# A change to a kernel

A Trainium2 kernel in raw Bass. Each change is traced through the code before it is run; then its result is given, and at the end why.

## The inputs

From the reference program:

~~~python
D_MODEL = 1024
BATCH = 1
SEQ = 256
DEPTH = 2
CHUNK = 64
N_META = 16
N_PAD = CHUNK - N_META
N_MIXERS = 2
RMS_EPS = 1e-6
L2_EPS = 1e-6
GDN_QK_HEADS = 8
GDN_V_HEADS = 16
GDN_HEAD_DIM = 128
GDN_CONV = 4
GDN_KEY_DIM = GDN_QK_HEADS * GDN_HEAD_DIM
GDN_VAL_DIM = GDN_V_HEADS * GDN_HEAD_DIM
GDN_QKV_DIM = 2 * GDN_KEY_DIM + GDN_VAL_DIM
GDN_IN = GDN_QKV_DIM + GDN_VAL_DIM + 2 * GDN_V_HEADS
ML_HEADS = 4
ML_QK_DIM = 128
ML_V_DIM = 256
ML_GATE_CAP = 15.0
ML_QK_TOT = ML_HEADS * ML_QK_DIM
ML_V_TOT = ML_HEADS * ML_V_DIM
ML_IN = 2 * ML_QK_TOT + 2 * ML_V_TOT + 2 * ML_HEADS
FFN_DIM = 2816
FFN_CONV = 3
N_GDN_LAYERS = (DEPTH + 1) // 2
N_ML_LAYERS = DEPTH // 2
DEPTH_2 = 1
MEM_LEN = 256
CHUNK_2 = 128
SG_GROUPS = 8
SG_GROUP_DIM = 64
SG_WIDTH = SG_GROUPS * SG_GROUP_DIM
MLA_HEADS = 8
MLA_NOPE = 64
MLA_ROPE = 32
MLA_V = 64
MLA_QK = MLA_NOPE + MLA_ROPE
MLA_Q_RANK = 384
MLA_KV_RANK = 256
MLA_WIDTH = MLA_HEADS * MLA_V
MEM_HEADS = 4
MEM_HEAD_DIM = 128
N_BRANCH = 3
def setup_inputs(seed=0):
    out = dict(first_inputs(seed))
    for name, value in second_inputs(seed + 1).items():
        if name != "x":
            out[name + "_2"] = value
    return out
def setup_inputs(seed=0):
    import zlib
    import numpy as np
    out = dict(_drawn_inputs(seed))
    spreads = {}
    factors = {'ffn_conv_b': 4.093,
     'ffn1_norm_2': 5.904,
     'mix_norm_2': 5.487,
     'b_gate_2': 8.0,
     'sg_ln_g_2': 22.352,
     'sg_ln_b_2': 47.763,
     'sg_b_2': 3.609,
     'mla_cq_norm_2': 8.0,
     'mla_ckv_norm_2': 8.0,
     'mla_q_norm_2': 8.0,
     'mla_k_norm_2': 8.0,
     'mem_norm_2': 8.0,
     'mem_q_norm_2': 8.0,
     'mem_k_norm_2': 8.0,
     'ffn2_norm_2': 6.057}
    for name, (base, spread) in spreads.items():
        noise = np.random.default_rng([zlib.crc32(name.encode()), seed]).standard_normal(out[name].shape)
        drawn = base * np.exp(spread * noise) if base else spread * noise
        out[name] = __import__('jax').numpy.asarray(drawn.astype(out[name].dtype))
    for name, factor in factors.items():
        out[name] = (out[name] * factor).astype(out[name].dtype)
    return out
~~~

## The kernel

This version passes the check below. Parts that the changes do not touch are left out, as marked.

~~~python
from contextlib import ExitStack
import numpy as np
import concourse.bass as bass
from concourse import mybir
F32 = mybir.dt.float32
F32R = mybir.dt.float32r
I32 = mybir.dt.int32
ALU = mybir.AluOpType
ACT = mybir.ActivationFunctionType
AX_X = mybir.AxisListType.X
P = 128
D = 1024
DB = D // P
SEQ = 256
META = 16
T = META + SEQ
TILES = [(0, META), (META, P), (META + P, P)]
HQ, HV = 8, 16
FF = 2816
FB = FF // P
ML_H = 4
MLA_H, NOPE, ROPE, QK = 8, 64, 32, 96
MEM_H = 4
# ... lines 24 to 29 left out
SLOTS = 4
SLOT = 2048
SPLIT_SLOTS = 2
WORK = 23100
BANKS = 4
PHASES = [
    ("gdn_ba", 1, 1, 1, 8, False), ("gdn_qkv", 16, 2, 1, 16, True), ("gdn_z", 8, 2, 1, 16, True), ("gdn_out", 8, 1, 1, 16, True),
# ... lines 37 to 46 stand in the diff
class Phase:
    def __init__(self, name, slabs, parts, per_product, blocks, split):
        self.name, self.slabs, self.parts, self.per_product, self.blocks, self.split = name, slabs, parts, per_product, blocks, split
        self.products = slabs * parts // per_product
        self.turn = SLOTS * per_product if parts < BANKS and per_product > 1 else SLOTS
# ... lines 52 to 54 left out
        ph = Phase(*args)
        ph.slab0, ph.product0, ph.part0, ph.word0 = slab, product, part, word
# ... lines 57 to 60 left out
        ph.end = product
        out[ph.name] = ph
    return out, slab, word
PLAN, SLABS, STREAM_WORDS = plan()
# ... lines 65 to 68 left out
    ph = SLAB_OF[n]
# ... lines 70 to 72 left out
    at = 0
# ... lines 74 to 91 left out
    def sem(self, name):
        if name not in self.sems:
            self.sems[name] = self.make_sem(name)
        return self.sems[name]
    def begin(self, name):
        self.pos[name] = 0
    def inc(self, ins, name, step=None):
        self.pos[name] = self.pos.get(name, 0) + 1
        if step is not None:
            key = (name, step)
            assert self.seen.get(key, self.pos[name]) == self.pos[name], key
            self.seen[key] = self.pos[name]
        self.seen[name] = max(self.seen.get(name, 0), self.pos[name])
        return ins.then_inc(self.sem(name), 1)
    def value(self, name, step, turn=0):
        per = self.counts.get(name, 1)
        at = per if step == "last" else self.counts.get((name, step), 1)
# ... lines 109 to 111 left out
    def at(self, name, step="last", turn=0):
        return self.sem(name), self.value(name, step, turn)
    def own(self, eng, name, turn=0):
# ... lines 115 to 117 left out
def program(nc, x_t, meta_t, mem_t, positions, stream, consts, params, sg_w_t, sg_bias, out_t, counts):
    with ExitStack() as ctx:
# ... lines 120 to 124 left out
        S = Steps(make_sem, counts)
        def sb(name, shape, dt=F32):
            return ctx.enter_context(nc.sbuf_tensor(name, shape, dt))
        ring = sb("ring", [P, SLOTS, SLOT])
# ... lines 129 to 132 left out
        Cn = sb("consts_sb", [P, N_CONST])
        Pm = sb("params_sb", [P, N_PARAM])
        hs = sb("hs", [P, DB, T])
        a = sb("a", [P, DB, T])
        mix = sb("mix", [P, DB, T])
        sq = sb("sq", [P, DB, T])
        rs = sb("rs", [P, 2, T])
# ... lines 140 to 142 left out
        ps = [ctx.enter_context(nc.psum_tensor(f"bank{i}", [P, 512], F32))[:, :] for i in range(8)]
        def cn(name, lo=0, n=None):
            at, size = CONST_COLS[name]
            return Cn[:, at + lo:at + lo + (size if n is None else n)]
# ... lines 147 to 149 left out
        def area(at, *shape, of=None):
            n = int(np.prod(shape))
            v = (work if of is None else of)[:, at:at + n]
            if len(shape) == 2:
                v = v.rearrange("p (a b) -> p a b", b=shape[1])
            if len(shape) == 3:
                v = v.rearrange("p (a b c) -> p a b c", b=shape[1], c=shape[2])
            return v
        ident, ones = cn("ident"), cn("ones")
        weights_in = [S.sem(f"weights_in{i}") for i in range(SLOTS)]
# ... lines 160 to 166 stand in the diff
                self.u = j if per_turn == 0 else i * per_turn + j
                self.at = j * size
                self.more = 0 if per_turn == 0 else i * (per_turn * size * ph.per_product)
                self.more4 = 0 if per_turn == 0 else i * (per_turn * size // BANKS)
            def ready(self, eng, m=0):
                eng.wait_ge(product_done, self.more + (self.ph.part0 + (self.at + m + 1) * self.ph.per_product))
            def bank(self, m=0):
                return ps[(self.ph.product0 + self.at + m) % BANKS]
            def free(self, ins, m=0):
                return ins.then_inc(bank_free[(self.ph.product0 + self.at + m) % BANKS], 1)
            def was_read(self, eng, m=0, before=0):
                b = self.ph.product0 + self.at + m - before
                eng.wait_ge(bank_free[b % BANKS], self.more4 + (b // BANKS + 2))
        hi_done, lo_done = S.sem("hi_done"), S.sem("lo_done")
        prepared = {"hi": 0, "lo": 0}
        def split_slab(eng, which, s, ph=None, i=None):
# ... lines 183 to 199 left out
        def each_product(eng, name, size, body, table=None, turns=None, split=None, late=None, lag=0):
# ... lines 201 to 247 left out
        def stream_pe(pe, name, x, n):
            ph = PLAN[name]
            kb = ph.blocks // ph.parts
            def slab(j, i, looped):
                nslab = ph.slab0 + j
                if ph.split:
                    done = SPLIT_AT[nslab] + 1
                    slot = (done - 1) % SPLIT_SLOTS
                    pe.wait_ge(lo_done, i * ph.turn + done if looped else done)
                else:
                    arrived = 16 * (nslab // SLOTS + 1)
                    pe.wait_ge(weights_in[nslab % SLOTS], i * (4 * ph.turn) + arrived if looped else arrived)
                for m in range(ph.parts):
                    part = j * ph.parts + m
                    b = ph.product0 + part // ph.per_product
                    free = b // BANKS + 1
                    begins, ends = part % ph.per_product == 0, part % ph.per_product == ph.per_product - 1
                    if begins:
                        pe.wait_ge(bank_free[b % BANKS], i * (ph.turn * ph.parts // ph.per_product // BANKS) + free if looped else free)
                    out = ps[b % BANKS][:, 0:n]
                    for k in range(kb):
                        at = (m * kb + k) * P
                        first, last = begins and k == 0, ends and k == kb - 1
                        kx = part % ph.per_product * kb + k
                        if ph.split:
                            hi, lo = x(m, kx)
                            pe.matmul(out, w_hi[:, slot, at:at + P], hi, start=first, stop=False)
                            pe.matmul(out, w_hi[:, slot, at:at + P], lo, start=False, stop=False)
                            mm = pe.matmul(out, w_lo[:, slot, at:at + P], hi, start=False, stop=last)
                        else:
                            mm = pe.matmul(out, ring[:, nslab % SLOTS, at:at + P], x(m, kx), start=first, stop=last)
                    mm.then_inc(product_done, 1)
            turns, done = ph.slabs // ph.turn, 0
            if turns >= 2:
                with pe.Fori(0, turns) as i:
                    for j in range(ph.turn):
                        slab(j, i, True)
                done = turns * ph.turn
            for j in range(done, ph.slabs):
                slab(j, 0, False)
        A_HI, A_LO = (area(at, DB, T, of=work_r) for at in (WORK - 2 * DB * T, WORK - DB * T))
        STEPS = 8
        def split_act(act, use, src, hi, blocks, n, ready=None):
            S.begin("x_hi")
            per = blocks // STEPS
            for i in range(STEPS):
                if ready is not None:
                    ready(per * i + per - 1)
                k = slice(per * i, per * i + per)
                S.inc(act.activation(hi[:, k, 0:n], src[:, k, 0:n], ACT.Copy), "x_hi", i)
        def split_dve(dve, use, src, hi, lo, blocks, n):
            S.begin("x_lo")
            per = blocks // STEPS
            for i in range(STEPS):
                k = slice(per * i, per * i + per)
                dve.wait_ge(*S.at("x_hi", i, use))
                S.inc(dve.tensor_tensor(lo[:, k, 0:n], src[:, k, 0:n], hi[:, k, 0:n].bitcast(F32), ALU.subtract), "x_lo", i)
        def split_input(pe, hi, lo, n, arrive=None):
# ... lines 306 to 310 left out
                return hi[:, k, 0:n], lo[:, k, 0:n]
# ... lines 312 to 318 stand in the diff
            S.inc(act.activation(sq[:, k, 0:n], src, ACT.Square), f"{kind}_act", f"sq{k}")
        def norm_act(act, use, src, blocks, n, width, ready=None, kind="norm"):
            if src is not None:
                for k in range(blocks):
                    if ready is not None:
                        ready(k)
# ... lines 325 to 336 stand in the diff
            dve.wait_ge(*S.at(f"{kind}_act", "rms", use))
            S.inc(dve.reciprocal(rs[:, 0, 0:n], rs[:, 1, 0:n]), f"{kind}_dve", "rstd")
            dve.wait_ge(*S.at(f"{kind}_dve", "rstd", use))
            if add is not None:
                S.begin("norm_add")
            for k in range(blocks + 1):
                if k < blocks:
                    S.inc(dve.scalar_tensor_tensor(out=dst(k), in0=src(k), scalar=gain(k), in1=rs[:, 0, 0:n],
                                                   op0=ALU.mult, op1=ALU.mult), f"{kind}_dve", f"k{k}")
                if add is not None and k >= 1:
                    dve.wait_ge(*S.at(f"{kind}_dve", f"k{k - 1}", use))
                    S.inc(dve.tensor_tensor(add[1](k - 1), add[1](k - 1), dst(k - 1), ALU.add), "norm_add", k - 1)
        rrow = sb("rrow", [HV, 2, T])
        def rown_act(act, use, squares, n, rows, scale, eps):
            S.begin("rown_act")
            for src, dst in squares:
# ... lines 353 to 359 stand in the diff
            S.inc(dve.reciprocal(rrow[0:rows, 0, 0:n], rrow[0:rows, 1, 0:n]), "rown_dve", "rows")
        def rown_pe(pe, use, sqr, blocks, per_row, n, rows):
            S.begin("rown_pe")
            if use == 3:
                pe.wait_ge(*S.at("mla_act", "ksq"))
            else:
                pe.wait_ge(S.sem("rown_squares"), (1, 2, 3, 3, 5)[use])
# ... lines 367 to 373 stand in the diff
        raw_c = area(8704, 4, T + 3)
        conv_y = area(8704 + 4 * (T + 3), 4, T)
        rows_at = 8704 + 8 * T + 12
        R_BETA, R_G, R_EG, R_EGL, R_NBEG, R_X, R_Y, R_A, R_Z = range(9)
        row = [work[0:HV, rows_at + i * T:rows_at + (i + 1) * T] for i in range(9)]
# ... lines 379 to 381 left out
        bc = area(8704, 16, T)
# ... lines 383 to 398 left out
        bc0 = area(2048, 64, META, of=spare)
# ... lines 400 to 427 left out
        scratch = nc.dram_tensor("rows_scratch", (64, T), F32, kind="Internal").ap()
# ... lines 429 to 433 left out
        def on_all(ap_tensor, offset, *dims):
            return bass.AP(ap_tensor.tensor, offset, [[0, P], *[list(d) for d in dims]])
        PSA, PSB, PSC, PSD = ps[4], ps[5], ps[6], ps[7]
# ... lines 437 to 482 left out
        def cols_dve(dve):
            dve.wait_ge(*S.at("rows_pe"))
            for c, (t0, n) in enumerate(TILES):
                src = PSB[0:n, c * 64:c * 64 + 64].rearrange("p (a b) -> p a b", b=HV)
                S.inc(dve.tensor_copy(colv[0:n, c, :, :], src[:, 0:3, :]), "cols_dve")
                S.inc(dve.tensor_copy(colb[0:n, c, :], src[:, 3, :]), "cols_dve")
        CONV_AHEAD = 4
        at, n = PARAM_COLS["gdn_conv"]
        gdn_taps = Pm[:, at:at + n].rearrange("p (b t) -> p b t", t=4)
        def qkv_act(act):
# ... lines 493 to 515 left out
        def bank(c, i):
            return ps[4 * (c % 2) + i]
# ... lines 518 to 523 left out
        def down(v, n):
            return v.unsqueeze(2).broadcast_to([v.shape[0], v.shape[1], n])
# ... lines 526 to 537 stand in the diff
                else:
                    pool.wait_ge(*S.at("first_pe", f"Y{l - 1}"))
                inc(pool.tensor_tensor(c0["Am"], c0["A0T"], over(lvl[0:META, l, 0:META], HV), ALU.mult), f"Am{l}")
# ... lines 541 to 547 stand in the diff
            own()
            inc(dve.tensor_tensor(c0["dec"], c0["dec"], down(colv[0:META, 0, 1, :], META), ALU.subtract), "diff")
# ... lines 550 to 575 left out
                inc(dve.tensor_copy(St0[:, 4 * b:4 * b + 4, :], tile4(ps[b])), "S" if b else None)
# ... lines 577 to 592 left out
                inc(act.activation(St0[:, 4 * b:4 * b + 4, :], tile4(ps[b]), ACT.Copy), "S" if b == 3 else None)
        def first_pe(pe):
# ... lines 595 to 631 left out
            for h in range(HV):
                mm = pe.matmul(ps[6][:, h * META:(h + 1) * META], vb0[0:META, h, :], c0["attn"][:, h, :], start=True, stop=True)
            inc(mm, "o")
# ... lines 635 to 648 stand in the diff
        def ahead_diff(dve, t):
# ... lines 650 to 671 left out
        def group_pool(pool, g, last):
# ... lines 673 to 681 left out
            for l in range(2, L1):
                for c in CHUNKS:
                    pool.wait_ge(*S.at("scan_pe", f"Y{c}.{l - 1}", g))
                    on_level(c, l)
# ... lines 686 to 692 stand in the diff
            inc = lambda ins, step=None: S.inc(ins, "scan_dve", step)
# ... lines 694 to 697 left out
            half = lambda v, i: tile4(v)[:, 2 * i:2 * i + 2, :]
# ... lines 699 to 739 left out
            inc(dve.tensor_tensor(St2, St2, tile4(bank(1, 3)), ALU.add), "S")
# ... lines 741 to 1096 left out
        def ml_norm_pool(pool):
            pool.wait_ge(*S.at("rown_dve", "rows", 2))
            pool.dma_start(scr_h, rrow[0:ML_H, 0, :]).then_inc(S.sem("ml_norm_out"), 16)
            pool.wait_ge(S.sem("ml_norm_out"), 16)
            pool.dma_start(mbc, on_all(scr_h, 0, (T, ML_H), (1, T))).then_inc(S.sem("ml_norm_in"), 16)
        def ml_gate_dve(dve):
            S.inc(dve.tensor_tensor(mlT[:, 16:24, :], hT, mlT[:, 16:24, :], ALU.mult), "mlg_dve")
        def ml_norm_dve(dve):
            dve.wait_ge(S.sem("ml_norm_in"), 16)
            S.own(dve, "mlg_dve")
            for k in range(8):
# ... lines 1108 to 1151 stand in the diff
                un.was_read(act, 1, before=8)
                un.free(act.activation(sg2[un.j % 4], un.bank()[:, 0:SEQ], ACT.Silu))
            each_product(act, name, 2, body, ACT.Silu, split="hi")
        def up_dve(dve, name):
            def body(un):
                un.ready(dve, 1)
                un.was_read(dve, 0)
                dve.wait_ge(*S.at("hid_pool", turn=un.u + (FB if name == "up3" else 0)))
                un.free(dve.tensor_tensor(h2_new[:, un.j % 4, :], un.bank(1)[:, 0:SEQ], sg2[un.j % 4], ALU.mult), 1)
            each_product(dve, name, 2, body, split="lo")
        def up_pool2(pool, name):
            def body(un):
                turn = un.u + (FB if name == "up3" else 0) + 4
# ... lines 1165 to 1184 left out
        def phase_read(eng, name, upto=None):
            ph = PLAN[name]
            total = ph.products if upto is None else upto
            for j in range(max(0, total - 4), total):
                Unit(ph, 1, j, 0, 0).was_read(eng)
# ... lines 1190 to 1193 left out
        qmT = area(u_at + 3072, MEM_H, SEQ)
        ckvT = area(u_at + 4096, 2, SEQ)
        gat = area(u_at + 4608, 24, SEQ)
        br_at = u_at + 4608 + 6144
# ... lines 1198 to 1202 left out
        def in_act(act):
            for name, fn, dst in (("in_uv", ACT.Gelu, lambda j: (uT if j < 4 else vT)[:, j % 4, :]),
                                  ("in_cq_kr", ACT.Copy, lambda j: cqT[:, j, :]),
                                  ("in_qm", ACT.Copy, lambda j: qmT[:, j, :]),
# ... lines 1207 to 1212 stand in the diff
        Wsg = area(0, 8, P)
# ... lines 1214 to 1290 left out
        sq_k = sq2[:, 0:2048].rearrange("p (a b) -> p a b", b=SEQ)
# ... lines 1292 to 1326 left out
        def mla_in_pe(pe):
# ... lines 1328 to 1331 left out
            pe.wait_ge(weights_in[slot], 16 * (MV.slab0 // SLOTS + 1))
            for m in range(2):
                b = MV.product0 + m
                pe.wait_ge(bank_free[b % BANKS], b // BANKS + 1)
                for k in range(2):
                    mm = pe.matmul(ps[b % BANKS][:, :], ckvn[:, k, m * P:(m + 1) * P], ring[:, slot, k * 512:(k + 1) * 512],
# ... lines 1338 to 1343 stand in the diff
                    pe.wait_ge(*S.at("rown_act", "root", 3))
                if i >= 2:
                    pe.wait_ge(*S.at("mla_dve", f"rope{i - 2}"))
# ... lines 1347 to 1371 left out
        def mla_rope_dve(dve):
# ... lines 1373 to 1377 left out
            for i in range(8):
# ... lines 1379 to 1382 left out
                inc(dve.tensor_tensor(x, x, both(trig[0:QK, 3, :]), ALU.mult))
# ... lines 1384 to 1389 stand in the diff
            pool.wait_ge(*S.at("rown_dve", "rows", 3))
            pool.dma_start(scr_q, rrow[:, 0, 0:SEQ]).then_inc(S.sem("mla_rows_out"), 16)
# ... lines 1392 to 1399 stand in the diff
                for x, gain, off in ((qmT, "mq_norm", 0), (kmem, "mk_norm", 4)):
                    S.inc(dve.scalar_tensor_tensor(out=x[:, h, :], in0=x[:, h, :], scalar=pm(gain), in1=sq_q[:, off + h, :],
                                                   op0=ALU.mult, op1=ALU.mult), "memq_dve")
# ... lines 1403 to 1408 stand in the diff
        def attention(eng, engine, kind):
            causal = kind == "mla"
            H = MLA_H if causal else MEM_H
            scale = (QK if causal else P) ** -0.5
            rows = QK if causal else P
            inc = lambda ins, step=None: S.inc(ins, f"{kind}att_{engine}", step)
            wait = lambda other, step: eng.wait_ge(*S.at(f"{kind}att_{other}", step))
# ... lines 1416 to 1424 left out
            if engine == "pe":
                def scores(h):
                    if h >= 2:
                        wait(*(("dve", f"read{h - 2}") if causal else ("act", f"e{h - 2}")))
# ... lines 1429 to 1431 left out
                scores(0)
# ... lines 1433 to 1438 stand in the diff
                    for i in range(2):
# ... lines 1440 to 1479 left out
            if engine == "act":
# ... lines 1481 to 1490 left out
                for h in range(H + 1):
                    if h < H:
                        st = soft[:, h % 2]
                        wait("dve", f"n{h}")
                        for i, (lo, hi) in enumerate(part):
                            src = prob[h % 2] if causal else ps[4 + h % 2]
                            inc(eng.activation(prob[h % 2][:, lo:hi], src[:, lo:hi], ACT.Exp, bias=st[:, 1, i:i + 1], scale=scale,
# ... lines 1498 to 1503 stand in the diff
            def body(un):
# ... lines 1505 to 1522 left out
        H1 = lambda k: hs[:, k, :]
        A1 = lambda k: a[:, k, :]
        M1 = lambda k: mix[:, k, :]
        H2 = lambda k: h2[:, k, :]
        A2 = lambda k: a[:, k, 0:SEQ]
        gain = lambda name, base=0: (lambda k: pm(name, base + k))
# ... lines 1529 to 1534 stand in the diff
            for n, ph in enumerate(SLAB_OF):
                size = ph.blocks * P
                if n - SLOTS in SPLIT_AT:
                    sp.wait_ge(lo_done, SPLIT_AT[n - SLOTS] + 1)
                elif n >= SLOTS:
                    sp.wait_ge(product_done, done_value(n - SLOTS))
                sp.dma_start(ring[:, n % SLOTS, 0:size],
                             stream[word:word + P * size].rearrange("(p c) -> p c", p=P)).then_inc(weights_in[n % SLOTS], 16)
                word += P * size
            phase_read(sp, "down3")
            sp.dma_start(out_t.rearrange("(k p) t -> p k t", p=P), h2).then_inc(S.sem("out_stored"), 16)
# ... lines 1546 to 1553 stand in the diff
            ml_pool(pool)
# ... lines 1555 to 1562 left out
            memq_pool(pool)
# ... lines 1564 to 1573 stand in the diff
            qkv_act(act)
            act.wait_ge(*S.at("qkv_act", turn=31 + CONV_AHEAD))
# ... lines 1576 to 1584 left out
            for layer in range(2):
                if layer:
# ... lines 1587 to 1593 left out
                    split_act(act, 5, hT, ML_HI, 8, T, ready=lambda k: act.wait_ge(*S.at("mln_dve", k)))
                    evac_mix_act(act, "ml_out", 5)
                norm_act(act, 1 + 4 * layer, None, 8, T, D)
                norm_act(act, 2 + 4 * layer, H1, 8, T, D, ready=lambda k: act.wait_ge(*S.at("norm_add", k, 2 * layer)))
                act.wait_ge(*S.at("ffn_zero", turn=layer))
                split_act(act, 3 + 3 * layer, a, A_HI, 8, T, ready=normed(act, 2 + 4 * layer))
# ... lines 1600 to 1614 stand in the diff
            norm_act(act, 0, lambda k: ckvT[:, k, :], 2, SEQ, 256, kind="ckv")
# ... lines 1616 to 1628 stand in the diff
        def _(dve):
            for i in range(BANKS):
                dve.memset(rs[:, 0, 4 * i:4 * i + 4], 0.0).then_inc(bank_free[i], 1)
            dve.memset(raw_c[:, :, 0:3], 0.0).then_inc(S.sem("qkv_dve"), CONV_AHEAD * 3)
            dve.memset(rs[:, 0, 16:20], 0.0).then_inc(S.sem("qkv_act"), CONV_AHEAD)
            dve.memset(rs[:, 0, 20:24], 0.0).then_inc(S.sem("up_dve"), 2 * 4)
            dve.memset(rs[:, 0, 32:36], 0.0).then_inc(S.sem("gate_dve"), 4 * 2)
            dve.memset(rs[:, 0, 36:40], 0.0).then_inc(S.sem("hid_pool"), 4 * 2)
            dve.memset(rs[:, 0, 24:28], 0.0).then_inc(S.sem("up_act"), 2)
            dve.memset(rs[:, 0, 28:32], 0.0).then_inc(S.sem("up_pool"), 2 * 3)
            for i in range(BANKS):
                dve.wait_ge(bank_free[i], 1)
            dve.wait_ge(S.sem("up_pool"), 6)
            dve.wait_ge(S.sem("qkv_act"), CONV_AHEAD)
# ... lines 1643 to 1645 left out
            dve.wait_ge(S.sem("up_dve"), 8)
# ... lines 1647 to 1653 stand in the diff
            rows_dve(dve)
# ... lines 1655 to 1665 left out
            for layer in range(2):
# ... lines 1667 to 1685 left out
                conv_up_dve(dve, layer)
# ... lines 1687 to 1703 stand in the diff
            norm_dve(dve, 0, SEQ, lambda k: cqT[:, k, :], gain("cq_norm"), lambda k: cqn[:, k, :], 3, kind="cq")
# ... lines 1705 to 1707 left out
            mla_in_dve(dve)
# ... lines 1709 to 1721 stand in the diff
        @block.tensor
        def _(pe):
            from_a = lambda m, k: a[:, k, :]
            a_parts = lambda use, n: split_input(pe, A_HI, A_LO, n, by_step(pe, use))
            norm_pe(pe, 0, 8, T)
            pe.wait_ge(*S.at("norm_dve", "k7", 0))
            stream_pe(pe, "gdn_ba", from_a, T)
            stream_pe(pe, "gdn_qkv", a_parts(0, T), T)
# ... lines 1730 to 1736 left out
            for layer in range(2):
# ... lines 1738 to 1748 left out
                norm_pe(pe, 2 + 4 * layer, 8, T)
# ... lines 1750 to 1763 stand in the diff
            norm_pe(pe, 0, 3, SEQ, kind="cq")
# ... lines 1765 to 1767 left out
            pe.wait_ge(*S.at("mla_dve", "heads"))
# ... lines 1769 to 1775 stand in the diff
            pe.wait_ge(*S.at("mematt_act", "o3"))
# ... lines 1777 to 1783 stand in the diff
def stream_layout(w):
    parts = []
    def cat(columns_, kb, per_slab):
        blocks = np.stack([c.reshape(kb, P, P) for c in columns_])
        m = blocks.shape[0]
        blocks = blocks.reshape(m // per_slab, per_slab * kb, P, P).transpose(0, 2, 1, 3)
        parts.append(np.ascontiguousarray(blocks).reshape(-1))
    def split(x):
        return [x[:, i:i + P] for i in range(0, x.shape[1], P)]
    def pad(x, places):
        out = np.zeros((x.shape[0], P), x.dtype)
        for at, src in places:
# ... lines 1796 to 1799 left out
        cat([b for pair in zip(g, u) for b in pair], DB, 2)
# ... lines 1801 to 1810 left out
    cat([pad(mi, [(0, mi[:, o4:o4 + ML_H]), (32, mi[:, o4 + ML_H:])])], DB, 1)
# ... lines 1812 to 1820 stand in the diff
    cat(split(wi[:, 1024:1408]) + [pad(wi, [(NOPE, wi[:, 1664:1696])])], DB, 2)
# ... lines 1822 to 1826 left out
    kpart = np.stack([pad(ukv, [(0, ukv[:, P * h:P * h + NOPE])]).reshape(2, P, P) for h in range(MLA_H)])
# ... lines 1828 to 1833 stand in the diff
    ffn(w["ffn2_w_gu_2"][0], w["ffn2_w_down_2"][0])
# ... lines 1835 to 1837 left out
def const_layout():
# ... lines 1839 to 1841 left out
        at, n = CONST_COLS[name]
# ... lines 1843 to 1856 left out
    half = ROPE // 2
# ... lines 1858 to 1862 left out
    row_of = np.zeros((P, 31))
# ... lines 1864 to 1877 left out
        at, n = PARAM_COLS[name]
# ... lines 1879 to 1892 left out
    for name, src in (("ffn1_norm", "ffn1_norm_2"), ("mix_norm", "mix_norm_2"), ("ffn2_norm", "ffn2_norm_2"), ("mem_norm", "mem_norm_2"),
                      ("b_gate", "b_gate_2"), ("sg_g", "sg_ln_g_2"), ("sg_b", "sg_ln_b_2"), ("cq_norm", "mla_cq_norm_2"),
                      ("ckv_norm", "mla_ckv_norm_2"), ("mq_norm", "mem_q_norm_2"), ("mk_norm", "mem_k_norm_2")):
# ... lines 1896 to 1924 left out
~~~

## The check

Each version is built for the chip and then run in the instruction-level simulator with its race detector on. The run must end, and the outputs must be finite and agree with the reference within bounds. A version can fail by a data race, a semaphore race, a deadlock, NaN or inf, wrong values, a read of memory that it has not written, or a refusal by the build. The simulator fills memory that was never written with NaN and refuses most reads of bytes that still belong to an earlier tile. The race detector takes semaphore waits and drains, with what follows from them, as order. Queue order serves between TensorE's matmuls and transposes, except in the row-tile case below; on another engine it does not order a compute instruction's write after an earlier compute instruction's read, whatever the distance. It also counts as data races, when nothing orders them, two engines on one PSUM bank and 32-partition quadrant, reads included; two matmuls from different row tiles of one tiling mode into one bank and quadrant; and two Pool instructions in which different Q7 cores both read or both write the same 16 partitions, the cores being counted from each operand's start partition. A wait on an engine's compute instruction covers its earlier compute instructions. Most reads of SBUF or PSUM bytes last written under another tensor's name are refused, padding included.

## Change 1, to the kernel above

~~~diff
--- before.py
+++ after.py
@@ -37,10 +37,10 @@
     ("up0", 22, 2, 1, 16, True), ("down0", 16, 1, 2, 11, True),
     ("ml_gates", 1, 1, 1, 8, False), ("ml_in", 12, 2, 1, 16, True), ("ml_out", 4, 2, 1, 16, True),
     ("up1", 22, 2, 1, 16, True), ("down1", 16, 1, 2, 11, True),
-    ("mem_k", 2, 2, 1, 16, False), ("mem_v", 2, 2, 1, 16, False),
     ("up2", 22, 2, 1, 16, True), ("down2", 16, 1, 2, 11, True),
     ("in_uv", 4, 2, 1, 16, True), ("in_cq_kr", 2, 2, 1, 16, True), ("in_qm", 2, 2, 1, 16, True), ("in_ckv", 1, 2, 1, 16, True),
     ("in_gates", 12, 2, 1, 16, True), ("mla_q", 2, 4, 1, 12, False), ("mla_k", 1, 8, 1, 16, False), ("mla_v", 1, 2, 1, 8, False),
+    ("mem_k", 2, 2, 1, 16, False), ("mem_v", 2, 2, 1, 16, False),
     ("branches", 8, 3, 1, 12, False), ("mix_out", 4, 2, 1, 16, False),
     ("up3", 22, 2, 1, 16, True), ("down3", 16, 1, 2, 11, True),
 ]
@@ -160,7 +160,7 @@
         product_done = S.sem("product_done")
         bank_free = [S.sem(f"bank_free{i}") for i in range(BANKS)]
         small_in = S.sem("small_in")
-        x_in = S.sem("x_in")
+        x_in = [S.sem(f"x_in{half}") for half in range(2)]
         class Unit:
             def __init__(self, ph, size, j, i, per_turn):
                 self.j, self.ph = j, ph
@@ -312,7 +312,7 @@
             return x
         def by_step(pe, use, per=1):
             return lambda k: pe.wait_ge(*S.at("x_lo", k // per, use)) if k % per == 0 else None
-        STAT = ps[4]
+        stat = {"norm": ps[4], "cq": ps[4], "ckv": ps[4], "mem": ps[7]}
         def square(act, k, src, n, kind="norm"):
             if k == 0:
                 S.begin(f"{kind}_act")
@@ -325,12 +325,14 @@
                     square(act, k, src(k), n, kind)
             act.preload_act_table(ACT.Sqrt)
             act.wait_ge(*S.at(f"{kind}_pe", "sums", use))
-            S.inc(act.activation(rs[:, 1, 0:n], STAT[:, 0:n], ACT.Sqrt, bias=cn("eps"), scale=1.0 / width), f"{kind}_act", "rms")
+            if use == 0 and kind == "norm":
+                act.wait_ge(S.sem("small_in"), 32)
+            S.inc(act.activation(rs[:, 1, 0:n], stat[kind][:, 0:n], ACT.Sqrt, bias=cn("eps"), scale=1.0 / width), f"{kind}_act", "rms")
         def norm_pe(pe, use, blocks, n, kind="norm"):
             S.begin(f"{kind}_pe")
             for k in range(blocks):
                 pe.wait_ge(*S.at(f"{kind}_act", f"sq{k}", use))
-                mm = pe.matmul(STAT[:, 0:n], ones, sq[:, k, 0:n], start=(k == 0), stop=(k == blocks - 1))
+                mm = pe.matmul(stat[kind][:, 0:n], ones, sq[:, k, 0:n], start=(k == 0), stop=(k == blocks - 1))
             S.inc(mm, f"{kind}_pe", "sums")
         def norm_dve(dve, use, n, src, gain, dst, blocks, add=None, kind="norm"):
             S.begin(f"{kind}_dve")
@@ -353,7 +355,7 @@
                 act.activation(dst, src, ACT.Square).then_inc(S.sem("rown_squares"), 1)
             act.preload_act_table(ACT.Sqrt)
             act.wait_ge(*S.at("rown_pe", "sums", use))
-            S.inc(act.activation(rrow[0:rows, 1, 0:n], ps[4][0:rows, 0:n], ACT.Sqrt, bias=eps[0:rows, :], scale=scale), "rown_act", "root")
+            S.inc(act.activation(rrow[0:rows, 1, 0:n], ps[7 if use == 4 else 4][0:rows, 0:n], ACT.Sqrt, bias=eps[0:rows, :], scale=scale), "rown_act", "root")
         def rown_dve(dve, use, n, rows):
             S.begin("rown_dve")
             dve.wait_ge(*S.at("rown_act", "root", use))
@@ -367,7 +369,7 @@
             for k in range(blocks):
                 src = sqr(k)
                 h = k // per_row
-                mm = pe.matmul(ps[4][0:rows, 0:n], cn("row_of", 15 - h, rows)[0:src.shape[0], :], src,
+                mm = pe.matmul(ps[7 if use == 4 else 4][0:rows, 0:n], cn("row_of", 15 - h, rows)[0:src.shape[0], :], src,
                                start=(k == 0), stop=(k == blocks - 1))
             S.inc(mm, "rown_pe", "sums")
         qkv = area(0, 32, T)
@@ -526,12 +528,18 @@
         def first_pool(pool):
             inc = lambda ins, step=None: S.inc(ins, "first_pool", step)
             pool.wait_ge(*S.at("rows_dve", "rows"))
+            for q, src in ((1, row[R_BETA]), (2, row[R_G]), (3, row[R_EG])):
+                pool.dma_start(scratch[16 * q:16 * q + 16, :], src).then_inc(S.sem("scan_rows_out"), 16)
+            pool.wait_ge(S.sem("scan_rows_out"), 48)
+            pool.wait_ge(*S.at("cols_dve"))
+            pool.wait_ge(*S.at("qkv_act", turn=31 + CONV_AHEAD))
+            pool.dma_start(bc0[:, 16:64, :], on_all(scratch, 16 * T, (T, 48), (1, META))).then_inc(S.sem("first_rows_in"), 16)
+            fetch_gate_rows(pool, 0)
             pool.wait_ge(*S.at("rown_dve", "rows", 0))
-            for q, src in enumerate((rrow[:, 0, :], row[R_BETA], row[R_G], row[R_EG])):
-                pool.dma_start(scratch[16 * q:16 * q + 16, :], src).then_inc(S.sem("scan_rows_out"), 16)
+            pool.dma_start(scratch[0:16, :], rrow[:, 0, :]).then_inc(S.sem("scan_rows_out"), 16)
             pool.wait_ge(S.sem("scan_rows_out"), 64)
-            pool.dma_start(bc0, on_all(scratch, 0, (T, 64), (1, META))).then_inc(S.sem("first_rows_in"), 16)
-            fetch_rows(pool, 0)
+            pool.dma_start(bc0[:, 0:16, :], on_all(scratch, 0, (T, 16), (1, META))).then_inc(S.sem("first_rows_in"), 16)
+            fetch_norm_rows(pool, 0)
             for l in range(1, L0):
                 if l == 1:
                     pool.wait_ge(*S.at("first_dve", "XT0"))
@@ -541,7 +549,7 @@
         def first_dve(dve):
             inc = lambda ins, step=None: S.inc(ins, "first_dve", step)
             own = lambda: S.own(dve, "first_dve")
-            dve.wait_ge(S.sem("first_rows_in"), 16)
+            dve.wait_ge(S.sem("first_rows_in"), 32)
             inc(dve.tensor_tensor(kn0, qkv[:, 8:16, 0:META], bc0[:, 8:16, :], ALU.mult))
             inc(dve.tensor_tensor(qn0, qkv[:, 0:8, 0:META], bc0[:, 0:8, :], ALU.mult), "kn")
             inc(dve.tensor_tensor(c0["dec"], bc0[0:META, 32:48, :], over(cn("causal")[0:META, 0:META], HV), ALU.add))
@@ -635,14 +643,15 @@
             for h in range(HV):
                 mm = pe.matmul(ps[h // 4][:, h % 4 * P:(h % 4 + 1) * P], ktl0[0:META, h, :], vb0[0:META, h, :], start=True, stop=True)
             inc(mm, "S")
-        def fetch_rows(pool, t):
-            pool.dma_start(bc[:, 0:2, :], on_all(scratch, t * (2 * T), (T, 2), (1, T))).then_inc(S.sem("bc_in"), 16)
-            pool.dma_start(bc[:, 2:4, :], on_all(scratch, t * (2 * T) + 8 * T, (T, 2), (1, T))).then_inc(S.sem("bc_in"), 16)
+        def fetch_gate_rows(pool, t):
             pool.dma_start(bc[:, 4:16, :].rearrange("p (a b) t -> p a b t", b=4),
                            on_all(scratch, t * (4 * T) + 16 * T, (16 * T, 3), (T, 4), (1, T))).then_inc(S.sem("bc_in"), 16)
+        def fetch_norm_rows(pool, t):
+            pool.dma_start(bc[:, 0:4, :].rearrange("p (a b) t -> p a b t", b=2),
+                           on_all(scratch, t * (2 * T), (8 * T, 2), (T, 2), (1, T))).then_inc(S.sem("bc_in"), 16)
         def ahead_kn(dve, t):
             S.begin("ahead_dve")
-            dve.wait_ge(S.sem("bc_in"), t * 48 + 48)
+            dve.wait_ge(S.sem("bc_in"), t * 32 + 32)
             qk = work[:, 0:16 * T].rearrange("p (s g h t) -> p s g h t", s=2, h=2, t=T)
             S.inc(dve.tensor_tensor(qn, qk[:, 0, t, :, :], bc[:, 0:2, :], ALU.mult), "ahead_dve")
             S.inc(dve.tensor_tensor(kn, qk[:, 1, t, :, :], bc[:, 2:4, :], ALU.mult), "ahead_dve", "kn")
@@ -686,7 +695,8 @@
                 if l == 3 and not last:
                     pool.wait_ge(*S.at("scan_dve", "decayed", g))
                     pool.wait_ge(*S.at("scan_pool", "qd", g))
-                    fetch_rows(pool, g + 1)
+                    fetch_gate_rows(pool, g + 1)
+                    fetch_norm_rows(pool, g + 1)
             if not last:
                 ahead_beta(pool, g + 1)
         def group_dve(dve, g, last):
@@ -1108,44 +1118,38 @@
                 S.inc(dve.scalar_tensor_tensor(out=hT[:, k, :], in0=mlT[:, 16 + k, :], scalar=pm("ml_norm", k), in1=mbc[:, k // 2, :],
                                                op0=ALU.mult, op1=ALU.mult), "mln_dve", k)
         h2 = hs[:, :, META:T]
-        mem_sb = area(0, DB, SEQ)
-        memn = area(2048, DB, SEQ)
-        kmem = area(4096, MEM_H, SEQ)
-        vmem = area(5120, 2, 512)
+        memn = area(4096, DB, SEQ)
+        kmem = mix[:, :, :].rearrange("p a b -> p (a b)")[:, 0:1024].rearrange("p (a b) -> p a b", b=SEQ)
+        vmem = mix[:, :, :].rearrange("p a b -> p (a b)")[:, 1024:2048].rearrange("p (a b) -> p a b", b=512)
         keep_at = 6144
         hid2_hi, hid2_lo = (area(keep_at + i * FB * SEQ, FB, SEQ, of=work_r) for i in range(2))
         sg2 = [area(keep_at + 2 * FB * SEQ + i * SEQ, SEQ) for i in range(4)]
         h2_new = mix[:, 0:4, 0:SEQ]
         def mem_pool(pool):
             pool.wait_ge(*S.at("norm_add", 7, 3))
-            pool.dma_start(mem_sb, mem_t.rearrange("(k p) t -> p k t", p=P)).then_inc(S.sem("mem_in"), 16)
-        def mem_act(act):
+            pool.dma_start(memn, mem_t.rearrange("(k p) t -> p k t", p=P)).then_inc(S.sem("mem_in"), 16)
+        def mem_squares(act):
             act.wait_ge(S.sem("mem_in"), 16)
-            norm_act(act, 8, lambda k: mem_sb[:, k, :], 8, SEQ, D)
-            ph = PLAN["mem_k"]
+            for k in range(DB):
+                square(act, k, memn[:, k, :], SEQ, "mem")
+        def mem_k_act(act):
             for j in range(4):
-                un = Unit(ph, 1, j, 0, 0)
+                un = Unit(PLAN["mem_k"], 1, j, 0, 0)
                 un.ready(act)
                 un.free(act.activation(kmem[:, j, :], un.bank()[:, 0:SEQ], ACT.Copy))
-            for j in range(4):
-                un = Unit(PLAN["mem_v"], 1, j, 0, 0)
-                un.ready(act)
-                un.free(act.activation(vmem[:, j % 2, j // 2 * SEQ:(j // 2 + 1) * SEQ], un.bank()[:, 0:SEQ], ACT.Copy))
-        def mem_pe(pe):
-            norm_pe(pe, 8, 8, SEQ)
-            pe.wait_ge(*S.at("norm_dve", "k7", 8))
-            stream_pe(pe, "mem_k", lambda m, k: memn[:, k, :], SEQ)
+        def mem_v_act(act, j):
+            un = Unit(PLAN["mem_v"], 1, j, 0, 0)
+            un.ready(act)
+            un.free(act.activation(vmem[:, j % 2, j // 2 * SEQ:(j // 2 + 1) * SEQ], un.bank()[:, 0:SEQ], ACT.Copy))
+        def mem_v_pe(pe, j):
             ph = PLAN["mem_v"]
-            for half in range(2):
-                n = ph.slab0 + half
-                pe.wait_ge(weights_in[n % SLOTS], 16 * (n // SLOTS + 1))
-                for m in range(2):
-                    b = ph.product0 + 2 * half + m
-                    pe.wait_ge(bank_free[b % BANKS], b // BANKS + 1)
-                    for k in range(8):
-                        mm = pe.matmul(ps[b % BANKS][:, 0:SEQ], memn[:, k, m * P:(m + 1) * P], ring[:, n % SLOTS, k * SEQ:(k + 1) * SEQ],
-                                       start=(k == 0), stop=(k == 7))
-                    mm.then_inc(product_done, 1)
+            n, b = ph.slab0 + j // 2, ph.product0 + j
+            pe.wait_ge(weights_in[n % SLOTS], 16 * (n // SLOTS + 1))
+            pe.wait_ge(bank_free[b % BANKS], b // BANKS + 1)
+            for k in range(8):
+                mm = pe.matmul(ps[b % BANKS][:, 0:SEQ], memn[:, k, j % 2 * P:(j % 2 + 1) * P], ring[:, n % SLOTS, k * SEQ:(k + 1) * SEQ],
+                               start=(k == 0), stop=(k == 7))
+            mm.then_inc(product_done, 1)
         def up_act(act, name):
             def body(un):
                 un.ready(act)
@@ -1207,6 +1211,7 @@
                                   ("in_ckv", ACT.Copy, lambda j: ckvT[:, j, :])):
                 each_product(act, name, 1, lambda un, fn=fn, dst=dst: (
                     un.ready(act), un.free(act.activation(dst(un.j), un.bank()[:, 0:SEQ], fn))), turns=0, split="hi")
+            mem_squares(act)
             each_product(act, "in_gates", 1, lambda un: (
                 un.ready(act), un.free(act.activation(gat[:, un.j, :], un.bank()[:, 0:SEQ], ACT.Sigmoid, bias=pm("b_gate", un.j)))),
                 turns=0, split="hi")
@@ -1338,6 +1343,8 @@
                                    start=(k == 0), stop=(k == 1))
                 mm.then_inc(product_done, 1)
             rown_pe(pe, 3, lambda k: (sq_q if k < 8 else sq_k)[0:QK, k % 8, :], 16, 1, SEQ, 16)
+            stream_pe(pe, "mem_k", lambda m, k: memn[:, k, :], SEQ)
+            rown_pe(pe, 4, lambda k: mem_sq[:, k, :], 8, 1, SEQ, 8)
             for i in range(8):
                 if i == 0:
                     pe.wait_ge(*S.at("mla_dve", "gained"))
@@ -1384,6 +1391,8 @@
                 own()
                 inc(dve.tensor_tensor(x, x, tmp, ALU.add))
                 own()
+                if i == 3:
+                    rown_dve(dve, 4, SEQ, 8)
                 inc(dve.tensor_tensor(x, x, (sq_q if i < 4 else sq_k)[0:QK, 2 * i % 8:2 * i % 8 + 2, :], ALU.mult), "heads" if i == 7 else None)
             own()
         def mla_pool(pool):
@@ -1392,8 +1401,9 @@
             pool.wait_ge(S.sem("mla_rows_out"), 16)
             pool.dma_start(sq_q, on_all(scr_q, 0, (SEQ, 8), (1, SEQ))).then_inc(S.sem("mla_rows_in"), 16)
             pool.dma_start(sq_k, on_all(scr_q, 8 * SEQ, (SEQ, 8), (1, SEQ))).then_inc(S.sem("mla_rows_in"), 16)
+        mem_sq = area(br_at + 1024, 8, SEQ)
         def memq_act(act):
-            rown_act(act, 4, [(qmT, sq_k[:, 0:4, :]), (kmem, sq_k[:, 4:8, :])], SEQ, 8, 1.0 / P, cn("eps"))
+            rown_act(act, 4, [(qmT, mem_sq[:, 0:4, :]), (kmem, mem_sq[:, 4:8, :])], SEQ, 8, 1.0 / P, cn("eps"))
         def memq_dve(dve):
             dve.wait_ge(S.sem("mem_rows_in"), 16)
             for h in range(4):
@@ -1403,6 +1413,7 @@
             S.own(dve, "memq_dve")
         def memq_pool(pool):
             pool.wait_ge(*S.at("rown_dve", "rows", 4))
+            pool.wait_ge(*S.at("mla_dve", "heads"))
             pool.dma_start(scr_c, rrow[0:8, 0, 0:SEQ]).then_inc(S.sem("mem_rows_out"), 16)
             pool.wait_ge(S.sem("mem_rows_out"), 16)
             pool.dma_start(sq_q, on_all(scr_c, 0, (SEQ, 8), (1, SEQ))).then_inc(S.sem("mem_rows_in"), 16)
@@ -1433,6 +1444,8 @@
                 for h in range(H):
                     if h + 1 < H:
                         scores(h + 1)
+                    if causal and h < 4:
+                        mem_v_pe(eng, h)
                     wait("dve", f"p{h}")
                     if h >= 1:
                         wait("act", f"pt{h - 1}")
@@ -1498,6 +1511,8 @@
                                                accum_out=st[:, 2, i:i + 1]), f"e{h}" if i else None)
                     if h >= 1:
                         finish(h - 1)
+                    if causal and 1 <= h <= 4:
+                        mem_v_act(eng, h - 1)
         merged = area(u_at, 8, SEQ)
         def branches_dve(dve):
             t1 = [mix2[:, i * SEQ:(i + 1) * SEQ] for i in range(2)]
@@ -1529,6 +1544,10 @@
         normed = lambda eng, use: (lambda k: eng.wait_ge(*S.at("norm_dve", f"k{k}", use)))
         @block.sync
         def _(sp):
+            for half in range(2):
+                rows = slice(half * D // 2, (half + 1) * D // 2)
+                sp.dma_start(hs[:, half * DB // 2:(half + 1) * DB // 2, META:T],
+                             x_t[rows, :].rearrange("(k p) t -> p k t", p=P)).then_inc(x_in[half], 16)
             sp.dma_start(Cn[:, :], consts).then_inc(S.sem("small_in"), 16)
             sp.dma_start(Pm[:, :], params).then_inc(S.sem("small_in"), 16)
             word = 0
@@ -1546,8 +1565,7 @@
             sp.wait_ge(S.sem("out_stored"), 16)
         @block.gpsimd
         def _(pool):
-            pool.dma_start(hs[:, :, META:T], x_t.rearrange("(k p) t -> p k t", p=P)).then_inc(S.sem("x_in"), 16)
-            pool.dma_start(hs[:, :, 0:META], meta_t.rearrange("(k p) t -> p k t", p=P)).then_inc(S.sem("x_in"), 16)
+            pool.dma_start(hs[:, :, 0:META], meta_t.rearrange("(k p) t -> p k t", p=P)).then_inc(S.sem("meta_in"), 16)
             scan_pool(pool)
             gate_pool(pool)
             conv_up_pool(pool, 0)
@@ -1564,10 +1582,9 @@
             up_pool2(pool, "up3")
         @block.scalar
         def _(act):
-            act.wait_ge(S.sem("small_in"), 32)
-            act.wait_ge(S.sem("x_in"), 32)
+            act.wait_ge(S.sem("meta_in"), 16)
             act.wait_ge(S.sem("group_out"), 1)
-            norm_act(act, 0, H1, 8, T, D)
+            norm_act(act, 0, H1, 8, T, D, ready=lambda k: act.wait_ge(x_in[k // (DB // 2)], 16))
             split_act(act, 0, a, A_HI, 8, T, ready=normed(act, 0))
             prepare(act, "hi", "gdn_qkv")
             rows_act(act)
@@ -1600,15 +1617,15 @@
                 conv_up_act(act, layer)
                 evac_mix_act(act, f"down{layer}", 3 + 4 * layer)
                 norm_act(act, 3 + 4 * layer, None, 8, T, D)
-            mem_act(act)
             prepare(act, "hi", "up2")
-            norm_act(act, 9, H2, 8, SEQ, D)
-            split_act(act, 7, a, A_HI, 8, SEQ, ready=normed(act, 9))
+            norm_act(act, 8, H2, 8, SEQ, D)
+            split_act(act, 7, a, A_HI, 8, SEQ, ready=normed(act, 8))
             up_act(act, "up2")
             residual_squares(act, "down2", "hi")
-            norm_act(act, 10, None, 8, SEQ, D)
-            split_act(act, 8, a, A_HI, 8, SEQ, ready=normed(act, 10))
+            norm_act(act, 9, None, 8, SEQ, D)
+            split_act(act, 8, a, A_HI, 8, SEQ, ready=normed(act, 9))
             in_act(act)
+            norm_act(act, 0, None, 8, SEQ, D, kind="mem")
             sg_act(act)
             norm_act(act, 0, lambda k: cqT[:, k, :], 3, SEQ, 384, kind="cq")
             act.wait_ge(*S.at("cq_dve", "k2", 0))
@@ -1616,13 +1633,14 @@
             rope_act(act)
             mla_in_act(act)
             rown_act(act, 3, [], SEQ, 16, 1.0 / QK, cn("eps"))
+            mem_k_act(act)
+            memq_act(act)
             attention(act, "act", "mla")
-            memq_act(act)
             attention(act, "act", "mem")
             prepare(act, "hi", "up3")
             residual_squares(act, "mix_out", None)
-            norm_act(act, 11, None, 8, SEQ, D)
-            split_act(act, 9, a, A_HI, 8, SEQ, ready=normed(act, 11))
+            norm_act(act, 10, None, 8, SEQ, D)
+            split_act(act, 9, a, A_HI, 8, SEQ, ready=normed(act, 10))
             up_act(act, "up3")
             each_product(act, "down3", 1, nothing, split="hi")
         @block.vector
@@ -1647,7 +1665,9 @@
             dve.memset(rs[:, 1, :], 0.0).then_inc(S.sem("group_out"), 1)
             dve.wait_ge(S.sem("group_out"), 1)
             dve.wait_ge(S.sem("small_in"), 32)
-            dve.wait_ge(S.sem("x_in"), 32)
+            for half in range(2):
+                dve.wait_ge(x_in[half], 16)
+            dve.wait_ge(S.sem("meta_in"), 16)
             norm_dve(dve, 0, T, H1, gain("norm_w", 0), A1, 8)
             split_dve(dve, 0, a, A_HI, A_LO, 8, T)
             prepare(dve, "lo", "gdn_qkv")
@@ -1687,17 +1707,16 @@
                 each_product(dve, f"down{layer}", 1, nothing, split="lo")
                 mix_was_read(dve, f"down{layer}")
                 norm_dve(dve, 3 + 4 * layer, T, M1, gain("norm_w", (4 * layer + 3) * DB), M1, 8, add=(2 * layer + 1, H1))
-            dve.wait_ge(S.sem("mem_in"), 16)
-            norm_dve(dve, 8, SEQ, lambda k: mem_sb[:, k, :], gain("mem_norm"), lambda k: memn[:, k, :], 8)
             prepare(dve, "lo", "up2")
-            norm_dve(dve, 9, SEQ, H2, gain("ffn1_norm"), A2, 8)
+            norm_dve(dve, 8, SEQ, H2, gain("ffn1_norm"), A2, 8)
             split_dve(dve, 7, a, A_HI, A_LO, 8, SEQ)
             up_dve(dve, "up2")
             down_dve(dve, "down2")
-            norm_dve(dve, 10, SEQ, H2, gain("mix_norm"), A2, 8)
+            norm_dve(dve, 9, SEQ, H2, gain("mix_norm"), A2, 8)
             split_dve(dve, 8, a, A_HI, A_LO, 8, SEQ)
             for name in ("in_uv", "in_cq_kr", "in_qm", "in_ckv", "in_gates"):
                 each_product(dve, name, 1, nothing, split="lo")
+            norm_dve(dve, 0, SEQ, lambda k: memn[:, k, :], gain("mem_norm"), lambda k: memn[:, k, :], 8, kind="mem")
             phase_read(dve, "in_uv")
             sg_dve(dve)
             phase_read(dve, "in_ckv")
@@ -1709,13 +1728,12 @@
             rown_dve(dve, 3, SEQ, 16)
             mla_rope_dve(dve)
             attention(dve, "dve", "mla")
-            rown_dve(dve, 4, SEQ, 8)
             memq_dve(dve)
             attention(dve, "dve", "mem")
             branches_dve(dve)
             mix_out_dve(dve)
             prepare(dve, "lo", "up3")
-            norm_dve(dve, 11, SEQ, H2, gain("ffn2_norm"), A2, 8)
+            norm_dve(dve, 10, SEQ, H2, gain("ffn2_norm"), A2, 8)
             split_dve(dve, 9, a, A_HI, A_LO, 8, SEQ)
             up_dve(dve, "up3")
             down_dve(dve, "down3")
@@ -1750,14 +1768,14 @@
                 stream_pe(pe, f"up{layer}", a_parts(3 + 3 * layer, T), T)
                 stream_pe(pe, f"down{layer}", hidden_input(pe, hid_hi, hid_lo, T, "up_pool", FB * layer + 2), T)
                 norm_pe(pe, 3 + 4 * layer, 8, T)
-            mem_pe(pe)
-            norm_pe(pe, 9, 8, SEQ)
+            norm_pe(pe, 8, 8, SEQ)
             stream_pe(pe, "up2", a_parts(7, SEQ), SEQ)
             stream_pe(pe, "down2", hidden_input(pe, hid2_hi, hid2_lo, SEQ, "hid_pool", 4), SEQ)
-            norm_pe(pe, 10, 8, SEQ)
+            norm_pe(pe, 9, 8, SEQ)
             in_x = a_parts(8, SEQ)
             for name in ("in_uv", "in_cq_kr", "in_qm", "in_ckv", "in_gates"):
                 stream_pe(pe, name, in_x, SEQ)
+            norm_pe(pe, 0, 8, SEQ, kind="mem")
             phase_read(pe, "in_uv")
             sg_pe(pe)
             pe.wait_ge(*S.at("sg_dve", "y3"))
@@ -1769,7 +1787,6 @@
             phase_read(pe, "mla_k")
             phase_read(pe, "mla_v")
             attention(pe, "pe", "mla")
-            rown_pe(pe, 4, lambda k: sq_k[:, k, :], 8, 1, SEQ, 8)
             pe.wait_ge(*S.at("memq_dve"))
             attention(pe, "pe", "mem")
             pe.wait_ge(*S.at("mlaatt_act", "o7"))
@@ -1777,7 +1794,7 @@
             stream_pe(pe, "branches", lambda m, k: yT[m % 3][:, k, :], SEQ)
             pe.wait_ge(*S.at("merge_dve"))
             stream_pe(pe, "mix_out", lambda m, k: merged[:, k, :], SEQ)
-            norm_pe(pe, 11, 8, SEQ)
+            norm_pe(pe, 10, 8, SEQ)
             stream_pe(pe, "up3", a_parts(9, SEQ), SEQ)
             stream_pe(pe, "down3", hidden_input(pe, hid2_hi, hid2_lo, SEQ, "hid_pool", FB + 4), SEQ)
     return S.seen
@@ -1812,9 +1829,6 @@
     cat(split(mi[:, :o4]), DB, 2)
     cat(split(w["ml_w_out"][0]), DB, 2)
     ffn(w["ffn_w_up"][1], w["ffn_w_down"][1])
-    mk = w["mem_w_kv_2"][0]
-    cat(split(mk[:, :512]), DB, 2)
-    parts.append(np.ascontiguousarray(mk[:, 512:].reshape(DB, P, 2, SEQ).transpose(2, 1, 0, 3)).reshape(-1))
     ffn(w["ffn1_w_gu_2"][0], w["ffn1_w_down_2"][0])
     wi = w["w_in_2"][0]
     cat(split(wi[:, 0:1024]), DB, 2)
@@ -1828,6 +1842,9 @@
     kpart = kpart.reshape(16, P, P).transpose(1, 0, 2).reshape(P, 16 * P)
     vpart = ukv.reshape(2, P, MLA_H, 2, NOPE)[:, :, :, 1, :].reshape(2, P, 512).transpose(1, 0, 2).reshape(P, 1024)
     parts += [kpart.reshape(-1), vpart.reshape(-1)]
+    mk = w["mem_w_kv_2"][0]
+    cat(split(mk[:, :512]), DB, 2)
+    parts.append(np.ascontiguousarray(mk[:, 512:].reshape(DB, P, 2, SEQ).transpose(2, 1, 0, 3)).reshape(-1))
     br = [split(w[n][0]) for n in ("w_branch_a_2", "w_branch_b_2", "w_branch_c_2")]
     cat([b[c] for c in range(DB) for b in br], 4, 3)
     cat(split(w["w_out_2"][0]), DB, 2)
~~~

### Trace

1. The hunks, in order.
   - PHASES: `mem_k`, `mem_v` move behind `mla_v`. This shifts slab0 and product0.
   - `x_in` becomes two semaphores.
   - `STAT` becomes `stat[kind]`: ps[4], or ps[7] for "mem".
   - `norm_act` gets a `small_in` wait just before the Sqrt of use 0.
   - `rown_act` and `rown_pe` use ps[7] for use 4.
   - `first_pool`: gate rows are sent before norm rows. `first_rows_in` now reaches 32, and `bc_in` takes 32 per group.
   - `memn` moves to work 4096..6144; `kmem` and `vmem` move into `mix`.
   - `mem_act` and `mem_pe` are split into pieces, and norm uses are renumbered.
   - `mem_squares` goes ahead of `in_gates`. `mem_k` and `rown_pe(4)` go into `mla_in_pe`, and `rown_dve(4)` into the rope at i == 3.
   - `mem_sq` is at br_at+1024.
   - `memq_pool` also waits for heads. `mem_v` goes into the mla attention.
   - SP issues x in two halves ahead of `consts` and `params`. Pool issues only meta, on `meta_in`.
   - Act drops its opening `small_in` wait.
   - `stream_layout` moves the mem weights.

2. Stream order. Removed before up2: 2+2 slabs and 4+4 products, both 0 mod SLOTS and BANKS, so later slot and bank phases keep their alignment. `stream_layout` places `mk` after `vpart` and before `br`, matching PHASES. PE runs mla_v, mem_k, mem_v 0..3, branches, also in that order. Closed.

3. Does splitting the row fetches break a count? `scan_rows_out`: three DMAs, wait 48, a fourth, wait 64; nothing else on it is in flight at either wait. `first_rows_in`: 16+16, and the wait is 32. `bc_in`: group t adds 32 and the wait is `t * 32 + 32`. Closed.

4. Does the early gate fetch land on live rows? bc[:, 4:16] is 8704+4·272 = 9792 up to 13056. `rows_at` is 8704+2176+12 = 10892, so the fetch covers row storage. BETA, G and EG have been stored by the 48 wait. The transposes of the rows precede `cols_dve`, which is waited for. conv_y (9804..10892) and the raw_c tail precede the last `qkv_act` turn, also waited for. Closed on the printed lines; readers in the omitted ones cannot be judged.

5. Start of the kernel: who orders `consts` for its first readers? SP issues
   `sp.dma_start(hs[:, half * DB // 2:...` twice, then `sp.dma_start(Cn[:, :], consts).then_inc(S.sem("small_in"), 16)`.
   Among the readers of Cn are:
   - Act: `bias=cn("eps")` in the Sqrt, behind the new `act.wait_ge(S.sem("small_in"), 32)`. Ordered.
   - DVE: `dve.wait_ge(S.sem("small_in"), 32)` still stands before `norm_dve`. Ordered.
   - PE: `norm_pe(pe, 0, 8, T)` is the first call that issues anything in the tensor block. It runs `mm = pe.matmul(stat[kind][:, 0:n], ones, sq[:, k, 0:n], ...)`, and `ones` is `cn("ones")`, a slice of Cn.

6. What does PE wait for before that matmul? Trip k = 0 has `pe.wait_ge(*S.at("norm_act", "sq0", 0))` and nothing else. Before the change, Act's first line was `act.wait_ge(S.sem("small_in"), 32)`, so sq0 implied that the constants had landed, and PE inherited the order. That line is deleted.
   - Act now reaches sq0 after `meta_in` ≥ 16, `group_out` ≥ 1 and `x_in[0]` ≥ 16.
   - `group_out` comes from `dve.memset(rs[:, 1, :], 0.0)`, which DVE issues before its own `small_in` wait, so it carries nothing about Cn.
   - `meta_in` is a Pool DMA.
   - `x_in[0]` is an earlier DMA on SP.

7. Could the SP queue supply the order? The Trainium skill's DMA page says two DMAs through the same engine are not ordered, and that only the full completion semaphore shows that data landed. Here the relation is weaker still: x_in[0] belongs to the DMA issued before `consts`, so its completion says nothing about the later one.
   - Middle trip k = 4: sq4 waits for x_in[1], also ahead of `consts`.
   - Last trip k = 7: the same.
   - The new Act wait stands after `act.wait_ge(*S.at(f"{kind}_pe", "sums", use))`, that is, after all eight matmuls.
   Every matmul of norm 0 therefore reads `ones` unordered with the DMA write of Cn. This is a data race in SBUF on every schedule. If PE also got there before the bytes, it would be a read of memory not yet written; the missing order exists either way.

8. mem norm. `mem_squares` writes sq after norm 9's sums were waited for, so PE has read the old sq. `norm_dve` in place on memn follows the "rms" wait, and rms follows the squares that read memn. PE reads memn in the mem_k stream after `sg_dve` y3, a later DVE instruction, which covers k7. Closed. Whether `sg_pe` touches ps[7] before Act's mem Sqrt is in omitted lines.

9. mem_sq overlap. If it lies over A_HI (from 23100−4352 = 18748), the last A_HI reader is in_gates. Act waited for those products in `in_act`, before `memq_act`. Closed.

10. Is `rrow[:, 1]` safe at use 4? Act order: root 3, `mem_k_act`, squares, `rown_pe` sums 4, then root 4 writes rrow[0:8, 1]. DVE's `rown_dve(3)` reads rrow[0:16, 1] after root 3. On the way to root 4, PE waits for bank_free of mla products, weights and squares. DVE's evacuations are in `mla_in_dve`, ahead of `rown_dve(3)`; `pe.wait_ge(*S.at("mla_dve", "gained"))` stands after `rown_pe(4)`. No printed wait puts the reciprocal's read before Act's overwrite. Formerly the mla attention stood between the two. This is a second unordered pair, write after read, far later in the run.

11. `rrow[:, 0]` at use 4: DVE writes it at i == 3. The mla rows must have come back through `mla_rows_in` for the earlier products with sq_q, which is after the `mla_rows_out` store read rrow. The exact wait is in omitted lines. `memq_pool` waits for heads before overwriting sq_q. Closed as far as printed.

12. Deadlock? PE mem_k needs mla evacuations, independent of mem. `rown_pe(4)` needs Act's squares, which need mem_k, already streamed. `mem_v_pe(0)` needs bank space freed by `mem_k_act`, done before the attention. `mem_v_act(h-1)` follows `mem_v_pe(h-1)`. No cycle seen.

13. Ranking. The first fault met is the first PE matmul reading `ones` with no path from `small_in`; it is certain and wholly in printed lines. The rrow overwrite of step 10 comes second and is of the same kind. An unwritten read is only a timing-dependent face of the first. The forecast is a data race on the constants tile.

Verdict before the run: it fails with a data race (chance of passing: 4 in 100).

### Result

The version failed with a data race.

~~~text
RaceCondition: Single-core race (core 0)
READ(consts_sb) without proper synchronization with prior op WRITE(consts_sb) that updates small_in to 16, but this READ only waited on small_in >= 0. The prior op is SDMA packets on HWDGE queue of SP (qSPDynamicHW) engines 0,1,2,3,4,5,6,7,8,9,10,11,12,13,14,15 (#2 on engine 0).
Prior Instruction I-54 :  SP DMACopy out=[dt.float32@consts_sb_set:[[2067, 128], [1, 2067]]] in=[dt.float32@in_consts_set:[[2067, 128], [1, 2067]]] queue=qSPDynamicHW mode=Copy oob_is_err=True cce_op=AluOpType.bypass single_packet=False ant_dge_precooked=True  update:S[small_in]+=16
Current Instruction I-6808 :  PE Matmult wait:S[norm_act]>=1 out=[dt.float32@bank4_set:[[512, 128], [1, 272]]] in=[dt.float32@sq_set:[[2176, 128], [1, 272]], dt.float32@consts_sb_set+128:[[2067, 128], [1, 128]]] start_tensor_calc=True stop_tensor_calc=False tile_size=(128, 128) tile_position=(0, 0) 
~~~

## Trying a fix

Steps 5 to 7 found this fault: I-6808 is norm 0's first PE matmul, I-54 the SP load of `consts`, and the read waits only on `norm_act` >= 1, `small_in` >= 0. PE needs `small_in` >= 32. Step 10's `rrow` overwrite needs a wait too, as do Act's `kmem` squares directly behind `mem_k_act`.

~~~diff
--- before.py
+++ after.py
@@ -1635,4 +1635,6 @@
             rown_act(act, 3, [], SEQ, 16, 1.0 / QK, cn("eps"))
             mem_k_act(act)
+            phase_read(act, "mem_k")
+            act.wait_ge(*S.at("rown_dve", "rows", 3))
             memq_act(act)
             attention(act, "act", "mla")
@@ -1742,4 +1744,5 @@
             from_a = lambda m, k: a[:, k, :]
             a_parts = lambda use, n: split_input(pe, A_HI, A_LO, n, by_step(pe, use))
+            pe.wait_ge(S.sem("small_in"), 32)
             norm_pe(pe, 0, 8, T)
             pe.wait_ge(*S.at("norm_dve", "k7", 0))
~~~

PE now waits for both constant loads, and Act's early squares keep their head start. `phase_read` waits for Act's own four `bank_free` increments before the squares read `kmem`; the `rows` wait puts the use 3 reciprocal before the use 4 root. Neither adds a count, and no cycle appears, since `rown_dve(3)` needs only root 3. The left-out users of ps[7], `spare` and `mix` could still hide a fault, so passing is likely but not sure. Chance of passing: 66 in 100.

The patched version failed with a data race.

~~~text
RaceCondition: Single-core race (core 0)
WRITE(hs) without proper synchronization with prior op READ(hs) which is Activation instruction #816, but this WRITE is only synchronized with Activation instructions through #815.
Prior Instruction I-3275 : ACT Activation out=[dt.float32@sq_set:[[2176, 128], [1, 256]]] in=[dt.float32@hs_set+16:[[2176, 128], [1, 256]], 0, 1, 0] func=ActivationFunctionType.Square  update:S[norm_act]++1
Current Instruction I-5920 : DVE TensorTensor wait:S[norm_dve]>=65 out=[dt.float32@hs_set:[[2176, 128], [1, 272]]] in=[dt.float32@hs_set:[[2176, 128], [1, 272]], dt.float32@mix_set:[[2176, 128], [1, 272]]] op=AluOpType.add  update:S[norm_add]++1
~~~

### A second try, on top of the first

The first fault, `ones` read before `consts` landed, is gone; a second one that it hid now shows. Activation #816 reads 256 columns of `hs` from column 16: block 0 of `H2`, squared in norm 8. The DVE add waits for `norm_dve` >= 65. Each use adds nine, one `rstd` and eight products, so 65 = 7·9 + 2 is use 7, product k0: the add completing layer 1's residual. Act thus squares `hs` unordered with that add. Formerly `mem_act` came first; its `mem_in` wait implied `norm_add` 7 at use 3, through `mem_pool`. Deleting `mem_act(act)` removed that. Act needs each block's `norm_add` wait, as norm 2 + 4·layer has. Similarly, the moved `rown_pe(4)` had ordered Act's last mla reads before PE's mem scores; `o7` must restore that.

~~~diff
--- before.py
+++ after.py
@@ -1619,5 +1619,5 @@
                 norm_act(act, 3 + 4 * layer, None, 8, T, D)
             prepare(act, "hi", "up2")
-            norm_act(act, 8, H2, 8, SEQ, D)
+            norm_act(act, 8, H2, 8, SEQ, D, ready=lambda k: act.wait_ge(*S.at("norm_add", k, 3)))
             split_act(act, 7, a, A_HI, 8, SEQ, ready=normed(act, 8))
             up_act(act, "up2")
@@ -1792,4 +1792,5 @@
             attention(pe, "pe", "mla")
             pe.wait_ge(*S.at("memq_dve"))
+            pe.wait_ge(*S.at("mlaatt_act", "o7"))
             attention(pe, "pe", "mem")
             pe.wait_ge(*S.at("mlaatt_act", "o7"))
~~~

Each square of norm 8 now follows the add of its block. The same wait carries DVE's read of `hs` in norm 8 and Act's later writes to `rs` and `sg2`. The `o7` wait needs only mla work that PE has already issued. Both names and turns are already in use, so no count changes and no cycle is seen. Left-out users of ps[7], `sq_q` and `mix` remain the risk, now that the run can reach further. Chance of passing: 62 in 100.

The patched version passed the check.

The pass confirms the patches together, though the patched version was not run on a chip. They cure both observed races, with more order than those two races ask for: the `rows` wait also holds `memq_act`'s squares, and `o7` holds PE's mem scores. "`o7` must restore that" is a guess at left-out lines: no run showed a race there. The `rrow` and `kmem` waits, too, went untested alone.

## Why change 1 failed

The Trainium skill's DMA page gives the first rule: only the full completion increment shows that data has landed, and the writes of two DMAs on one queue or engine are not ordered. `x_in` completing therefore proves nothing about `consts`. Before the change, Act's opening wait put its first square, and so PE's first matmul, after both constant loads.

The second rule concerns `hs`: an engine that reads a block needs a path, direct or through other engines, from the write that completes it. `mem_act` had supplied that path to norm 8 without naming it, since `mem_pool` issues the memory load only after `norm_add`. Moving that work later took the order away from lines that the change only renumbered.

A chip is exposed too: PE can multiply by whatever SBUF held before, giving wrong sums when the load is late. How often that happens was not run.

The trace in hindsight. Steps 5 to 7 decided the first result. The trace did not name the norm 8 squares: step 1 lists the split of `mem_act` and the renumbering, but no step asks what `mem_in` had ordered, and the second run failed there. Step 13's ranking missed it: this race, and not the `rrow` overwrite, came second. Step 10's overwrite of `rrow[0:8, 1]`, part of the `rrow[0:16, 1]` that DVE reads, was shown by no run; the patched version orders it. Also unnamed and shown by no run: `memq_act` squared `kmem` right after Act's own copies with no printed wait, which `phase_read` now supplies. Steps 4, 8, 9 and 11 rest partly on left-out lines; step 9 opens on an unproved overlap, since `u_at` is not printed.

To carry over. When a wait is moved later or deleted, alone or with the call that held it, list every later line, on the same engine and on others, that had inherited its order, and find for each a path that still stands, direct or through other engines, from the completing event, such as a DMA's completion semaphore or an earlier reader's last read, to its first read or overwrite.
